# A change to a kernel

A Trainium2 kernel in Tile. Each change is traced through the code before it is run; then its result is given, and at the end why.

## The inputs

From the reference program:

~~~python
D_MODEL = 1024
BATCH = 1
SEQ = 256
DEPTH = 1
N_HEADS = 8
QK_NOPE_DIM = 64
QK_ROPE_DIM = 32
V_HEAD_DIM = 64
Q_LORA_RANK = 384
KV_LORA_RANK = 256
ROPE_BASE = 10000.0
Q_BLOCK = 128
QK_DIM = QK_NOPE_DIM + QK_ROPE_DIM
ATTN_WIDTH = N_HEADS * V_HEAD_DIM
CONV_CHANNELS = 512
CONV_KERNEL = 31
N_GROUPS = 4
EXPERTS_PER_GROUP = 8
TOP_K_IN_GROUP = 2
D_EXPERT = 128
EPS = 1e-6
SPLIT_POINTS = tuple(int(v) for v in np.cumsum([Q_LORA_RANK, KV_LORA_RANK, QK_ROPE_DIM, 2 * CONV_CHANNELS]))
IN_COLS = Q_LORA_RANK + KV_LORA_RANK + QK_ROPE_DIM + 2 * CONV_CHANNELS + 2 * D_MODEL
DEPTH_2 = 2
CHUNK = 64
N_MIXERS = 2
GDN_QK_HEADS = 8
GDN_V_HEADS = 16
GDN_HEAD_DIM = 128
GDN_QK_WIDTH = GDN_QK_HEADS * GDN_HEAD_DIM
GDN_V_WIDTH = GDN_V_HEADS * GDN_HEAD_DIM
GDN_CONV_CH = 2 * GDN_QK_WIDTH + GDN_V_WIDTH
GDN_IN_WIDTH = GDN_CONV_CH + GDN_V_WIDTH + 2 * GDN_V_HEADS
CONV_WIDTH = 4
FOX_HEADS = 16
FOX_HEAD_DIM = 64
FOX_WIDTH = FOX_HEADS * FOX_HEAD_DIM
def setup_inputs(seed=0):
    out = dict(first_inputs(seed))
    for name, value in second_inputs(seed + 1).items():
        if name != "x":
            out[name + "_2"] = value
    return out
def setup_inputs(seed=0):
    import zlib
    import numpy as np
    out = dict(_drawn_inputs(seed))
    spreads = {}
    factors = {'ada_b': 3.096,
     'norm1_g': 8.0,
     'norm2_g': 5.966,
     'q_norm_g': 8.0,
     'kv_norm_g': 8.0,
     'conv_b': 8.0,
     'conv_ln_g': 8.0,
     'conv_ln_b': 8.0,
     'router_group_b': 8.0,
     'router_expert_b': 8.0,
     'final_norm_g': 2.706,
     'ada_b_2': 3.192,
     'a_norm_w_2': 3.118,
     'b_qn_w_2': 8.0,
     'b_kn_w_2': 8.0,
     'b_f_bias_2': 27.64}
    for name, (base, spread) in spreads.items():
        noise = np.random.default_rng([zlib.crc32(name.encode()), seed]).standard_normal(out[name].shape)
        drawn = base * np.exp(spread * noise) if base else spread * noise
        out[name] = __import__('jax').numpy.asarray(drawn.astype(out[name].dtype))
    for name, factor in factors.items():
        out[name] = (out[name] * factor).astype(out[name].dtype)
    return out
~~~

## The kernel

This version passes the check below. Parts that the changes do not touch are left out, as marked.

~~~python
import math
from contextlib import ExitStack
from types import SimpleNamespace
import numpy as np
import concourse.bacc as bacc
import concourse.bass as bass
import concourse.tile as tile
from concourse import mybir
from concourse.bass_utils import run_bass_kernel_spmd
F = mybir.dt.float32
R = mybir.dt.float32r
B16 = mybir.dt.bfloat16
# ... lines 13 to 130 left out
        while self.q and (j is None or j in self.q):
# ... lines 132 to 136 left out
class Kern:
    def __init__(self, tc, ctx, inp, out, taps=None):
        self.tc, self.nc, self.ctx, self.inp, self.out, self.taps = tc, tc.nc, ctx, inp, out, taps
        self.const = ctx.enter_context(tc.tile_pool(name="const", bufs=1))
        self.wp = ctx.enter_context(tc.tile_pool(name="weights", bufs=1))
        self.sm = ctx.enter_context(tc.tile_pool(name="small", bufs=2))
        self.res = ctx.enter_context(tc.tile_pool(name="resid", bufs=1))
        self.dr = ctx.enter_context(tc.tile_pool(name="rows", bufs=4, space=bass.MemoryType.DRAM))
        self.ps = ctx.enter_context(tc.tile_pool(name="psum", bufs=1, space=PSUM))
        self.NR, self.NH = 4, 4
# ... lines 147 to 154 left out
        if self.taps is None or name not in self.taps:
# ... lines 156 to 204 left out
    def vec_load(self, rows_list):
        nc = self.nc
        n = sum(r.shape[0] for r in rows_list)
        raw = self.sm.tile([n, 128], F, name="vecraw", bufs=2)
        o = 0
        for r in rows_list:
            nc.sync.dma_start(raw[o:o + r.shape[0], :], r)
            o += r.shape[0]
        return raw
    def vec_turn(self, raw, name):
        nc = self.nc
        n = raw.shape[0]
        p = self.ptp()
        nc.tensor.transpose(p[:, :n], raw, self.ident[:n, :n])
# ... lines 219 to 221 left out
    def wdma(self, w2d, k0, kn, n0, n):
        raw = self.wp.tile([128, 2048], F, name="raw", bufs=self.NR)
        v = raw[:, :kn * n].rearrange("p (k n) -> p k n", k=kn)
# ... lines 225 to 234 left out
    def wpieces(self, w2d, ka, kb, n0, n, hl=None):
# ... lines 236 to 246 left out
        def hi(pc, v, ks, i):
            if i == 0:
                kn = pc[1]
                pair = hl() if hl else [self.wp.tile([128, 2048], R, name="hl", bufs=self.NH) for _ in range(2)]
# ... lines 251 to 264 left out
    def gemm_tok_g(self, h, ko, w2d, n0, n, evac, psum=None):
# ... lines 266 to 269 left out
        def body():
            nc, pieces = self.nc, st["pc"]
            hh, hl = h
# ... lines 273 to 280 left out
            for t, (k0, kn, whi, wlo) in order:
                for k in range(kn):
                    kk = k0 + k
                    a = hh[:, kk, t * 128:(t + 1) * 128]
                    b = hl[:, kk, t * 128:(t + 1) * 128]
# ... lines 286 to 300 left out
    def gemm_wide(self, h, ko, w2d, n0, evac, n=256, step=8):
        pts = []
        def make(ka, kb):
# ... lines 304 to 307 left out
            def body():
# ... lines 309 to 311 left out
                hh, hl = h
                (k0, kn, whi, wlo), = st["pc"]
                cost = 0.0
                for t in range(2):
                    for k in range(kn):
                        kk = k0 + k
                        a = hh[:, kk, t * 128:(t + 1) * 128]
                        b = hl[:, kk, t * 128:(t + 1) * 128]
# ... lines 320 to 331 left out
    def gemm_tok_m(self, h, ko, w2d, n0, n, evac, i0, hl=None):
        st = {}
        def load():
            st["pc"], todo = self.wpieces(w2d, 0, ko, n0, n, hl)
# ... lines 336 to 352 left out
    def gemm_parts(self, h, ko, w2d, n0, evac, parts, hl=None):
        st, pts = {}, {}
        def make(i, ts, ka, kb):
            def load():
                if i:
                    return []
                st["pc"], todo = self.wpieces(w2d, 0, ko, n0, 256, hl)
# ... lines 360 to 377 left out
    def gemm_feat_g(self, h, ko, w2d, n0, n, evac):
# ... lines 379 to 382 left out
        def body():
            nc, pieces = self.nc, st["pc"]
            hh, hl = h
            cost = 0.0
            for bp in range(n // 256):
                p = self.pmm().rearrange("p (b t) -> p b t", b=2)
                for b in range(2):
                    c0 = bp * 256 + b * 128
                    for k0, kn, whi, wlo in pieces:
                        for k in range(kn):
# ... lines 393 to 395 left out
                            nc.tensor.matmul(p[:, b, :], wa, hl[:, kk, :], start=False, stop=False)
# ... lines 397 to 415 left out
    def ada_load(self, w2d, ci, tiles=None):
        wv = w2d.rearrange("(p j) n -> p j n", j=8)
        out = []
        for hf in range(2):
            if tiles:
                raw = tiles(hf) if callable(tiles) else tiles[hf]
            elif hf and self.second:
                raw = self.ring(4, "raw4", F, 2048)
            else:
                raw = self.wp.tile([128, 2048], F, name="raw", bufs=self.NR)
            v = raw.rearrange("p (j n) -> p j n", j=4)
# ... lines 427 to 460 left out
    def ada_send(self, part, r0, ci, out, hf, strided):
        nc = self.nc
        q = self.ada_q or nc.scalar
        d = self.dr.tile([4, 512], F, name="part")
        q.dma_start(d, part[0:128:32, :])
        sl = slice(64 * hf, 64 * hf + 64)
# ... lines 467 to 484 left out
    def row_put(self, cols):
# ... lines 486 to 490 left out
        d = self.dr.tile([1024], F, name="row")
# ... lines 492 to 604 left out
    def rope_tables(self, keep, pos):
# ... lines 606 to 609 left out
        for nm, src, n in (("c", pc, 2), ("r", prow, 256)):
            if n == 2:
                hi_i, lo_i = [pool.tile([128, 2], I32, name=f"p{i}") for i in "hl"]
                hi_f, lo_f = [pool.tile([128, 2], F, name=f"pf{i}") for i in "hl"]
# ... lines 614 to 683 left out
    def block1a(self):
        nc, tc, inp, feed = self.nc, self.tc, self.inp, self.feed
        const = self.const
        with tc.tile_pool(name="p1", bufs=1) as pool, tc.manual_schedule(engines=MANUAL):
# ... lines 688 to 697 left out
            x = self.res.tile([128, 2, 1024], F, name="x")
# ... lines 699 to 771 left out
    def block1_rest(self, pool, U, x, h, crep, u, ql, kvl, qss, kss, gq, gk, vraw, craw):
# ... lines 773 to 793 left out
        def spare():
            return [self.ring(2 + i, f"hl{i}", R, 2048) for i in range(2)]
# ... lines 796 to 889 left out
        feed.finish(guq[1])
        feed.side(rope(qv[:, :, :, 64:96], qv[:, :, :, 64:96], 8), 2.0)
        feed.finish(adas[0])
        feed.pops, feed.lead = 1, 2
        for i in range(8):
            last = gate(i)
            feed.add(last, adas[2 + i])
        feed.finish(ga1)
        gt1, rowd = U("gt1r", "T0", 1024), []
        feed.chain((30.0, lambda: rowd.append(self.row_put(cols["gt1"]))), (10.0, lambda: self.row_get(rowd[0], gt1)))
        self.tap("q", q)
        self.tap("k", k)
        ah = U("ah", "T1", 4, 256, dt=R)
        al = U("al", "T2", 4, 256, dt=R)
        def turned(hd, qk, p):
            nc.scalar.activation(qk, p, AF.Copy)
        def group(i, po, rs):
            of = pool.tile([128, 2, 256], F, name="of1", tag="A2", bufs=3)
            nc.vector.reciprocal(rs, rs)
            nc.vector.tensor_tensor(of.rearrange("p t (h d) -> p t h d", h=4), po,
                                    rs[:, :, :, None].to_broadcast([128, 2, 4, 64]), OP.mult)
            def turn():
                p = self.ptp().rearrange("p (k t) -> p k t", k=2)
                for b in range(2):
                    for t in range(2):
                        nc.tensor.transpose(p[:, b, t * 128:(t + 1) * 128], of[:, t, 128 * b:128 * b + 128], ident)
                sl = slice(2 * i, 2 * i + 2)
                nc.scalar.activation(ah[:, sl, :], p, AF.Copy)
                nc.vector.tensor_sub(al[:, sl, :], p, ah[:, sl, :].bitcast(F))
                done.add(i)
            feed.later(turn, 4.0)
        s2, s3 = [[o[:, i] for i in range(4)]
                  for o in [o.rearrange("p s (a n) -> p s a n", a=2)
                            for o in (self.ring(2, "pp", F, 4, 512), self.ring(3, "qk", F, 4, 512))]]
        self.attend(pool, 8, 96, lambda t, hd: (qv[:, t, hd, :], k[:, t, hd, :]), turned,
                    lambda t: (self.maskb[:, t, :], 0), 2, 96.0 ** -0.5, lambda kt, hd: v[:, kt, hd, :],
                    group, self.ATT1_STEP, slots={"P": s2[:3], "qkT": s3[:3], "PT": [s2[3], s3[3]]})
        yh = U("yh", "H0", 8, 256, dt=R)
        yl = U("yl", "H1", 8, 256, dt=R)
        uh = U("u_hi", "T4", 4, 256, dt=R)
        ul = U("u_lo", "T5", 4, 256, dt=R)
        def wo(i):
            def ev(bp, p):
                sl = slice(4 * i + 2 * bp, 4 * i + 2 * bp + 2)
                nc.vector.tensor_mul(gates[0][:, sl, :], p, gates[0][:, sl, :])
            return self.gemm_feat_g((ah, al), 4, inp["w_o_attn"][0], 512 * i, 512, ev)
        def wc(i):
            def ev(bp, p):
                s0 = 4 * i + 2 * bp
                sl = slice(s0, s0 + 2)
                t2 = pool.tile([128, 2, 256], F, name="yt", tag="A2", bufs=3)
                nc.vector.tensor_mul(t2, p, gates[1][:, sl, :])
                nc.vector.tensor_add(t2, gates[0][:, sl, :], t2)
                nc.scalar.activation(yh[:, sl, :], t2, AF.Copy)
# ... lines 944 to 949 stand in the diff
                for t in range(2):
                    yt = pool.tile([128, 256], F, name="yg", tag="A2", bufs=3)
# ... lines 952 to 957 stand in the diff
        xt, lgp = [], []
        def copy(i):
            xt[i] = (xt[i], self.sm.tile([128, 2, 256], F, name="hft", bufs=2))
            nc.vector.tensor_copy(xt[i][1], xt[i][0])
        def route(i):
            if not lgp:
                lgp.extend(self.ptp()[:, :36] for _ in range(2))
            for k in range(2):
                for t in range(2):
                    nc.tensor.matmul(lgp[t], xt[i][1][:, k, t * 128:(t + 1) * 128], self.rw[:, 2 * i + k, :],
                                     start=i + k == 0, stop=i + k == 4)
        def router():
            a2, b2 = const.tile([128, 8], F, name="a2"), cols["b2"]
            nc.vector.scalar_tensor_tensor(a2, cols["sc2"], 1.0, self.g2, op0=OP.add, op1=OP.mult)
            self.a2s = const.tile([128, 8], F, name="a2s")
            self.b2s = cols["b2s"]
            nc.vector.scalar_tensor_tensor(self.a2s, cols["sc2s"], 1.0, self.g2s, op0=OP.add, op1=OP.mult)
            p = self.ptp()[:, :36]
            for k in range(8):
                nc.tensor.matmul(p, b2[:, k:k + 1].to_broadcast([128, 128]), self.rw[:, k, :],
                                 start=k == 0, stop=k == 7)
            nc.vector.tensor_add(self.rb, p, self.rb)
            nc.vector.tensor_tensor(self.rw, self.rw, a2[:, :, None].to_broadcast([128, 8, 36]), OP.mult)
        self.mods = [self.ada2(0, 2 + j, lambda hf, j=j: self.ring(2 * j + hf, "adam", F, 2048),
                               self.crep2b if j else None) for j in range(2)]
        def load():
            self.mods[1].todo = self.mods[1].load()
            return []
        ahead = Job(load, lambda: iter(()), split=False)
        two = [wo(0), wo(1), wc(0), wc(1), self.mods[0], w2(0), w2(1), ahead, w2(2), w2(3)]
        feed.hold = two[0]
        feed.ahead, feed.lead = self.AHEAD, 0
        feed.add(*two)
        feed.exhaust(conv)
        pm = self.ptp()[:, :256]
        for b in range(4):
            nc.tensor.matmul(pm, self.ones, cv[:, b, :], start=b == 0, stop=b == 3)
        mu = U("mu", "T5", 256)
        nc.scalar.activation(mu, pm, AF.Copy, scale=1.0 / 512)
        sq = U("csq", "T3", 4, 256)
        for b in range(4):
            nc.vector.tensor_sub(cv[:, b, :], cv[:, b, :], mu)
            nc.scalar.activation(sq[:, b, :], cv[:, b, :], AF.Square)
        feed.until(lambda: feed.q[0] is two[0] and done == {0, 1})
        for i in range(2):
            nc.scalar.activation(gates[i], gates[i], AF.Sigmoid)
        feed.hold = None
        feed.run(1.2)
        pv_ = self.ptp()
        for t in range(2):
            for b in range(4):
                nc.tensor.matmul(pv_[:, t:t + 1], sq[:, b, t * 128:(t + 1) * 128], self.ones[:, 0:1],
                                 start=b == 0, stop=b == 3)
        var = pool.tile([128, 2], F, name="cvar")
# ... lines 1012 to 1045 left out
            for t in range(2):
                for a, src in enumerate(qk_of(t, hd)):
                    nc.tensor.transpose(p[:, a, t * 128:(t + 1) * 128], src, ident)
            turned(hd, qk, p)
            st[hd]["qk"] = qk
        def score(hd):
            qk = st[hd]["qk"]
            s = self.ptp().rearrange("p (t k) -> p t k", t=2)
            for t in range(2):
                m, c0 = mask(t)
                nc.tensor.matmul(s[:, t, :nks[t]], qk[:, 0, t * 128:(t + 1) * 128], qk[:, 1, :nks[t]],
                                 start=True, stop=False)
                nc.tensor.matmul(s[:, t, c0:c0 + m.shape[-1]], self.identb, m, start=False, stop=True)
            nb = self.sm.tile([128, 2], F, name="snb", bufs=6)
            P = st[hd]["P"] = slots["P"][hd % 3] if slots else pool.tile([128, 2, 256], F, name="P", bufs=3)
            if nks[0] == 256:
                nc.vector.reduce_max(nb, s, axis=AX.X)
            else:
                for t in range(2):
                    nc.vector.reduce_max(nb[:, t:t + 1], s[:, t, :nks[t]], axis=AX.X)
            nc.vector.tensor_scalar(nb, nb, -scale, None, op0=OP.mult)
            for t in range(2):
                nc.scalar.activation(P[:, t, :nks[t]], s[:, t, :nks[t]], AF.Exp, scale=scale, bias=nb[:, t:t + 1],
                                     accum_out=rs[:, hd // 4, t, hd % 4:hd % 4 + 1])
        def pturn(hd):
            P = st[hd]["P"]
            pt = self.ptp().rearrange("p (k q) -> p k q", k=2)
            for kt, t in pairs:
                nc.tensor.transpose(pt[:, kt, t * 128:(t + 1) * 128], P[:, t, kt * 128:(kt + 1) * 128], ident)
            PT = slots["PT"][hd % 2] if slots else pool.tile([128, 2, 256], F, name="PT", bufs=2)
            if full == 2:
                nc.scalar.activation(PT, pt, AF.Copy)
            else:
                nc.scalar.activation(PT[:, 0, :], pt[:, 0, :], AF.Copy)
                nc.vector.tensor_copy(PT[:, 1, 128:], pt[:, 1, 128:])
            st[hd]["PT"] = PT
        def weigh(hd):
            i, j = hd // 4, hd % 4
            if j == 0:
                st[hd]["po"] = self.ptp().rearrange("p (t h d) -> p t h d", t=2, h=4)
            po, PT = st[4 * i]["po"], st[hd]["PT"]
            for t in range(2):
                kts = range(nks[t] // 128)
                for kt in kts:
                    nc.tensor.matmul(po[:, t, j], PT[:, kt, t * 128:(t + 1) * 128], v_of(kt, hd),
                                     start=kt == 0, stop=kt == kts[-1])
            if j == 3:
                group(i, po, rs[:, i])
        self.staged(n, (turn, score, pturn, weigh), step)
    def staged(self, n, stages, us):
        m = len(stages)
        for r in range(n + m - 1):
            for j in range(m):
                if 0 <= r - j < n:
# ... lines 1100 to 1107 stand in the diff
    DQ = "0000"
    SEQ = ["k0 k1 k2 k3", "z0 z1 v0 b0 v1 b1 z2 z3 b2 v2", "v4 v5 v6 z4 v7 z5 z6 z7", "b3 v3"]
    REST, LO_ALL = 2, True
    GATES = (2, 3)
    TURN_WAIT = (2.0, 2.0, 8.0)
    READ2, FIN2, QA = 5.0, 9.0, 1
    READ, FIN, AHEAD, ROUTE = 9.0, 9.0, 5, 2.0
    def ffn1(self, pool, nt, xs, c0, gu, wslot, x="", groups=None):
        nc, b = self.nc, 1
        M = 32 * nt
        pg = self.ptp()[:, :256]
        for ss, k in [(ss, k) for ss in (groups or [range(nt)]) for k in range(8)]:
            for s in ss:
                nc.tensor.matmul(pg[32 * s:32 * s + 32, :], xs[:, k, c0 + 32 * s:c0 + 32 * s + 32],
                                 gu[s][:, :, k * 128:(k + 1) * 128], start=k == 0, stop=k == 7)
        sg = pool.tile([128, 128], F, name="esg" + x, bufs=b)
        nc.scalar.activation(sg[:M], pg[:M, 0:128], AF.Silu)
        hid = pool.tile([128, 128], F, name="ehid" + x, bufs=b)
        nc.vector.scalar_tensor_tensor(hid[:M], pg[:M, 128:256], wslot[:M], sg[:M], op0=OP.mult, op1=OP.mult)
        return hid
    def ffn_turn(self, pool, nt, hid, x=""):
        nc = self.nc
        M = 32 * nt
        pt = self.ptp()
        nc.tensor.transpose(pt[:, :M], hid[:M, :], self.ident[:M, :M])
        hT = pool.tile([128, 128], F, name="ehT" + x, bufs=1)
        nc.vector.tensor_copy(hT[:, :M], pt[:, :M])
        return hT
    def ffn2(self, pool, nt, hT, dn, x=""):
        nc = self.nc
        M = 32 * nt
        out = []
        for n in range(2):
            py = self.ptp() if n else self.pmm()
            sl = slice(n * 512, (n + 1) * 512)
            for s in range(nt):
                nc.tensor.matmul(py[32 * s:32 * s + 32, :], hT[:, 32 * s:32 * s + 32], dn[s][n],
                                 start=True, stop=True)
            yh = pool.tile([128, 512], R, name="eyh", bufs=2)
            yl = self.sm.tile([128, 512], R, name="eyl", tag="hft", bufs=2)
            ys = self.sm.tile([128, 512], F, name="eys", tag="part", bufs=1)[:M]
            nc.vector.tensor_mul(ys, py[:M], self.gt2[:M, sl])
            nc.scalar.activation(yh[:M], ys, AF.Copy)
            nc.vector.tensor_sub(yl[:M], ys, yh[:M].bitcast(F))
            out.append((yh, yl))
        return out
    def ffn3(self, nt, ys, acc, first, last, PT, ns=(0, 1)):
        nc = self.nc
        M = 32 * nt
        for n in ns:
            yh, yl = ys[n]
            for t in range(2):
                w = PT[:M, t * 128:(t + 1) * 128]
                nc.tensor.matmul(acc[t][n], w, yh[:M], start=first, stop=False)
                nc.tensor.matmul(acc[t][n], w, yl[:M], start=False, stop=last)
    def one_hots(self, pool, iota, c0, n, slot, wk, x="x", pf=None):
# ... lines 1164 to 1217 left out
    def dyn_index(self, pool, j, tag):
# ... lines 1219 to 1221 left out
        i2 = pool.tile([128, 32], F, name="dind2" + tag)
        nc.vector.scalar_tensor_tensor(i2, self.oend, float(j), ind, op0=OP.is_gt, op1=OP.mult)
        r = pool.tile([128, 2], F, name="dr" + tag)
        nc.vector.tensor_mul(ind, i2, self.eio)
        nc.vector.reduce_sum(r[:, 0:1], ind, axis=AX.X)
        nc.vector.reduce_sum(r[:, 1:2], i2, axis=AX.X)
        nc.vector.tensor_scalar(r[:, 0:1], r[:, 0:1], 128.0, self.pidf, op0=OP.mult, op1=OP.add)
        nc.vector.tensor_scalar(r[:, 1:2], r[:, 1:2], -65536.0, 65536.0, op0=OP.mult, op1=OP.add)
        idx = pool.tile([128, 1], I32, name="didx" + tag)
        nc.vector.tensor_add(idx, r[:, 0:1], r[:, 1:2])
        return idx
    def dyn_load(self, idxs, gu, dd):
        nc, inp = self.nc, self.inp
        for d in gu + [dd]:
            nc.gpsimd.memset(d, 0.0)
        gv = inp["expert_w_gate"].rearrange("l g e (p j) f -> (l g e p) (j f)", j=8)
        uv = inp["expert_w_up"].rearrange("l g e (p j) f -> (l g e p) (j f)", j=8)
        dv = inp["expert_w_down"].rearrange("l g e f d -> (l g e f) d")
        for j, idx in enumerate(idxs):
            for dst, src in ((gu[j][:, 0, :], gv), (gu[j][:, 1, :], uv), (dd[:, j, :], dv)):
                nc.gpsimd.indirect_dma_start(out=dst, out_offset=None, in_=src,
                                             in_offset=bass.IndirectOffsetOnAxis(ap=idx[:, 0:1], axis=0),
                                             bounds_check=32 * 128 - 1, oob_is_err=False)
        return gu, [[dd[:, j, 512 * n:512 * n + 512] for n in range(2)] for j in range(len(idxs))]
    def moe_consts(self):
        nc, inp, c = self.nc, self.inp, self.const
        self.g2s = c.tile([128, 8], F, name="g2s")
        nc.sync.dma_start(self.g2s, inp["norm2_g"][0].rearrange("(p j) -> p j", j=8))
        self.rw = c.tile([128, 8, 36], F, name="rw")
        nc.sync.dma_start(self.rw[:, :, 0:32], inp["router_expert_w"][0].rearrange("(k p) n -> p k n", p=128))
        nc.sync.dma_start(self.rw[:, :, 32:36], inp["router_group_w"][0].rearrange("(k p) n -> p k n", p=128))
        self.rb = c.tile([128, 36], F, name="rb")
        nc.sync.dma_start(self.rb[:, 0:32], bcast(inp["router_expert_b"][0], 128))
        nc.sync.dma_start(self.rb[:, 32:36], bcast(inp["router_group_b"][0], 128))
        eio = self.sm.tile([128, 32], F, name="eio", tag="hft", bufs=2)
        nc.gpsimd.iota(eio, pattern=[[1, 32]], base=0, channel_multiplier=0,
                       allow_small_or_imprecise_dtypes=True)
        self.n512, self.iom, self.rev = [c.tile([128, n], dt, name=nm) for nm, n, dt in
                                         (("n512", 128, B16), ("iom", 32, F), ("rev", 32, F))]
        nc.vector.tensor_scalar(self.n512, self.identb, -512.0, None, op0=OP.mult)
        nc.vector.tensor_scalar(self.iom, eio, -512.0, None, op0=OP.add)
        nc.vector.tensor_scalar(self.rev, eio, -1.0, 32.0, op0=OP.mult, op1=OP.add)
    def moe(self, x):
        nc, tc, inp, feed = self.nc, self.tc, self.inp, self.feed
        with tc.tile_pool(name="p2", bufs=1, reuse_waits="tile") as pool:
            made = {}
            def T(name, *shape, dt=F):
                if name not in made:
                    made[name] = pool.tile([128] + list(shape), dt, name=name)
                return made[name]
            gate = inp["expert_w_gate"].rearrange("l g e (p j) f -> (l g e) p (j f)", j=8)
            up = inp["expert_w_up"].rearrange("l g e (p j) f -> (l g e) p (j f)", j=8)
            down = inp["expert_w_down"].rearrange("l g e f d -> (l g e) f d")
# ... lines 1275 to 1291 stand in the diff
                elif q == 7:
                    nc.sync.dma_start(by_columns(e), down[28:32, :, 512 * (s - 4):512 * (s - 4) + 512]
                                      .rearrange("e f d -> f e d"))
                else:
                    s2 = 4 * q + 2 * (s - 4)
                    nc.sync.dma_start(e, down[s2:s2 + 2].rearrange("e f d -> f e d"))
            def by_columns(e):
                return e.rearrange("p a n -> p (a n)").rearrange("p (e n) -> p e n", e=4)
            def ahead(q):
                for i in range(6 * q, 6 * q + 6):
                    if i not in loaded:
                        eload(i)
            def spare():
                if not extra:
                    extra.extend(ering(t) for t in ("r1", "raw"))
                return extra
            def quad(q):
                ahead(q)
                e = [loaded[6 * q + s] for s in range(6)]
                if q == 7:
                    return e[:4], [[by_columns(o)[:, s] for o in e[4:]] for s in range(4)]
                return e[:4], [[e[4 + s // 2][:, s % 2, 512 * n:512 * n + 512] for n in range(2)] for s in range(4)]
            with tc.manual_schedule(engines=MOE_MANUAL):
                def own(name, *shape, dt=F, bufs=1):
                    return [pool.tile([128] + list(shape), dt, name=name, bufs=bufs) for _ in range(bufs)][0]
                self.xnp = [T(n, 2, 8, 128, dt=R) for n in ("xnh", "xnl")]
                hot = own("hot", 2, 288, dt=R)
                own("PTs", 256, dt=R, bufs=2)
                own("eyh", 512, dt=R, bufs=2)
                own("xs8", 8, 32)
                OH = T("OH", 2, 2, 32)
                T("e2", 2, 32)
                for t in ("ex0", "ex1", "ex2", "ex3"):
                    made[t] = ering(t)
                own("xs", 8, 256)
                self.gt2 = T("gt2r", 1024)
                for n in ("esg", "ehid", "ehT"):
                    own(n, 128)
                for n in ("oh1q", "oh2q", "so", "rks"):
                    T(n, 2, 32)
                tio, iota = T("tio", 256, dt=B16), T("iota", 32)
                made["ex4"] = ering("ex4")
                feed.add(self.mods[1])
                for k, i in enumerate(self.EFIRST):
                    if k == 5:
                        nc.sync.dma_start(self.gt2, bcast(self.gt2d, 128))
                    eload(i)
            iom, rev, n512 = self.iom, self.rev, self.n512
            tid = T("tid", 2)
            for o, pat, b, m in ((iota, [[1, 32]], 0, 0), (tid, [[128, 2]], 1, 1), (tio, [[1, 256]], 1, 0)):
                nc.gpsimd.iota(o, pattern=pat, base=b, channel_multiplier=m, allow_small_or_imprecise_dtypes=True)
            self.eio = iota[:, 0:32]
            xp = pool.tile([128, 2, 8, 128], F, name="xs", bufs=1)
            rows = [x[:, t].rearrange("q (p j) -> q j p", j=8) for t in range(2)]
            for t in range(2):
                nc.gpsimd.tensor_copy(xp[:, t, :, 0:96], rows[t][:, :, 0:96])
            with tc.manual_schedule(engines=MOE_MANUAL | {ET.DVE}):
                warm = T("warm", 1)
                nc.gpsimd.memset(warm, 0.0)
                nc.scalar.activation(warm, warm, AF.Exp)
                for t in range(2):
                    nc.scalar.activation(xp[:, t, :, 96:128], rows[t][:, :, 96:128], AF.Copy)
                r = self.rstd_parts(self.ssq4, 1024)
                lg = T("lg", 2, 36)
                for t in range(2):
                    nc.vector.scalar_tensor_tensor(lg[:, t, :], self.lgp[t], r[:, t:t + 1], self.rb,
                                                   op0=OP.mult, op1=OP.add)
                self.tap("lg", lg)
                def first_max(src, m, n, name, op=OP.is_equal, oh=None):
                    eq = T(name + "q", 2, n)
                    mr = T(name + "r", 2)
                    for t in range(2):
                        nc.vector.scalar_tensor_tensor(eq[:, t, :], src[:, t, :], m[:, t:t + 1], rev[:, 0:n],
                                                       op0=OP.is_equal, op1=OP.mult)
                    nc.vector.reduce_max(mr, eq, axis=AX.X)
                    oh = T(name, 2, n) if oh is None else oh
                    nc.vector.tensor_tensor(oh, rev[:, None, 0:n].to_broadcast([128, 2, n]),
                                            mr[:, :, None].to_broadcast([128, 2, n]), op)
                    return oh
                gl = lg[:, :, 32:36]
                gm = T("gm", 2)
                nc.vector.reduce_max(gm, gl, axis=AX.X)
                ge = T("ge", 2, 4)
                nc.vector.tensor_tensor(ge, gl, gm[:, :, None].to_broadcast([128, 2, 4]), OP.subtract)
                nc.scalar.activation(ge, ge, AF.Exp)
                nc.scalar.activation(self.crep2b, self.crep2, AF.Copy)
                for t in range(2):
                    nc.scalar.activation(self.xnp[0][:, t], xp[:, t], AF.Copy, scale=r[:, t:t + 1])
                ohg = first_max(gl, gm, 4, "ohg", OP.not_equal)
                lm4 = T("lm", 2, 4, 8)
                nc.vector.scalar_tensor_tensor(lm4, ohg[:, :, :, None].to_broadcast([128, 2, 4, 8]), NEG,
                                               lg[:, :, 0:32].rearrange("p t (g e) -> p t g e", g=4),
                                               op0=OP.mult, op1=OP.add)
                lm = lm4.rearrange("p t g e -> p t (g e)")
                m1 = T("m1", 2)
                nc.vector.reduce_max(m1, lm, axis=AX.X)
                oh1 = first_max(lm, m1, 32, "oh1", oh=OH[:, 0])
                e2 = T("e2", 2, 32)
                nc.vector.scalar_tensor_tensor(e2, oh1, NEG, lm, op0=OP.mult, op1=OP.add)
                mx2 = T("mx2", 2)
                nc.vector.reduce_max(mx2, e2, axis=AX.X)
                dd = T("dd", 2)
                nc.vector.tensor_sub(dd, mx2, m1)
                nc.scalar.activation(dd, dd, AF.Exp)
                nc.scalar.activation(warm, warm, AF.Silu)
                self.ada_q = nc.gpsimd
                feed.run(100.0)
                self.ada_q = None
                oh2 = first_max(e2, mx2, 32, "oh2", oh=OH[:, 1])
                mm = T("mm2", 2, 32, dt=B16)
                nc.vector.tensor_add(mm, oh1, oh2)
                prk = self.ptp()
                rk = prk[:, 0:64].rearrange("p (t e) -> p t e", t=2)
                cnt_ = prk[:, 64:96]
                for t in range(2):
                    nc.tensor.matmul(rk[:, t], n512, mm[:, t], start=True, stop=False)
                    if t:
                        nc.tensor.matmul(rk[:, 1], self.onesb, mm[:, 0], start=False, stop=False)
                    nc.tensor.matmul(rk[:, t], self.tribf, mm[:, t], start=False, stop=True)
# ... lines 1411 to 1416 left out
            with tc.manual_schedule(engines=MOE_MANUAL):
# ... lines 1418 to 1474 left out
                self.moe_loop(pool, x, iota, iom, rk, wk, hot, at, bw, tio, overflow, etile, quad, ahead, spare)
# ... lines 1476 to 1480 left out
    def moe_loop(self, pool, x, iota, iom, rk, wk, hot, at, bw, tio, overflow, etile, quad, ahead, spare):
# ... lines 1482 to 1485 left out
        xs[8] = pool.tile([128, 8, 32], F, name="xs8", bufs=1)
        ws8 = pool.tile([128, 1], F, name="ws8")
        def pair(m):
            xp = pool.tile([128, 8, 256], F, name="xs", bufs=1)
            xs[2 * m], xs[2 * m + 1] = xp[:, :, 0:128], xp[:, :, 128:256]
            n, outs = 256, [(xp, 0, 256)]
            if m == 1:
                n, outs = 288, outs + [(xs[8], 256, 288)]
            self.gather(hot, n, outs, m == 0)
            if m < 3:
                self.picks(hot, iom, rk, m + 1)
        def weights(i):
            q = order[i]
            if q < 8:
                st[q]["w"] = quad(q)
            if q == 2:
                gu, dn = [etile()], etile()[:, 0:1, :]
                st[8]["w"] = self.dyn_load(late["didx"], gu, dn)
        def s1(i):
            q = order[i]
            s = st[q]
            s["nt"] = 4 if q < 8 else 1
            s["hid"] = self.ffn1(pool, s["nt"], xs[q], 0, s["w"][0], self.slots[:, 8 + q:9 + q] if q < 8 else ws8,
                                 groups=[(0, 1), (2, 3)] if i == 8 else None)
        def s2(i):
            s = st[order[i]]
            s["y"] = self.ffn2(pool, s["nt"], s["hT"], s["w"][1])
        def turn(i):
            s = st[order[i]]
            s["hT"] = self.ffn_turn(pool, s["nt"], s["hid"])
        def side(i):
            q = order[i]
            PT = st[q]["PT"] = pool.tile([128, 256], R, name="PTs", bufs=2)
            if q < 8:
                nc.vector.tensor_scalar(PT, tio, self.slots[:, q:q + 1], None, op0=OP.is_equal)
            else:
                self.slot_side(pool, late["pw"], 0, 32, PT, ws8)
        def s3(i, *ns):
            q = order[i]
            s = st[q]
            self.ffn3(s["nt"], s["y"], self.acc, i == 0, i == 8, s["PT"], ns)
        weights(0)
        pair(0)
        p = self.ptp()[:, :16]
        for k in range(2):
            for t in range(2):
                for g in range(4):
                    nc.tensor.matmul(p[32 * g:32 * g + 32], at[:, k, t], bw[:, k, t, g], start=k + t == 0, stop=k + t == 2)
        self.slots = pool.tile([128, 16], F, name="slots")
        nc.vector.tensor_copy(self.slots, p)
        acc = self.acc = [[self.pmm(), self.ptp()] for _ in range(2)]
        side(0)
        tot, late["slots"], late["didx"] = overflow()
        late["pw"], _ = self.one_hots(pool, iota, 0, 32, late["slots"], wk, "8", hot[:, :, 256:288])
        s1(0)
        weights(1)
        for i in range(9):
            if i == 0:
                s1(1)
                turn(0)
            else:
                if i > 1:
                    s1(i)
                else:
                    pair(1)
                s3(i - 1, 0)
                turn(i)
                s3(i - 1, 1)
            if i in (1, 4):
                feed.round()
            if i == 2:
                rv = nc.values_load(tot[0:1, 0:1], min_val=0, max_val=16)
                tc.mark_branch_hint_location('spill', 'LikelyTaken', sorted(MANUAL, key=str))
            if 0 < i < 8:
                weights(i + 1)
            if i in (2, 3):
                ahead(i + 2)
            if i < 8:
                side(i + 1)
            if i in (4, 6):
                pair((i + 1) // 2)
            if i == 4:
                self.spill(pool, rv, late["slots"], wk, iota, x, acc, spare)
            s2(i)
            if i in (0, 4, 5):
                ahead({0: 3, 4: 6, 5: 7}[i])
        s3(8, 0, 1)
    def spill(self, pool, rv, slots, wk, iota, x, acc, spare):
        nc, tc = self.nc, self.tc
        def tiles(j):
            with tc.If(rv > j, label="spill" if j == 1 else None):
                pwx, pfx = self.one_hots(pool, iota, 32 * j, 32, slots, wk)
                gux, dnx = spare()
                dnx = dnx[:, 0:1, :]
                self.dyn_load([self.dyn_index(pool, j, "m")], [gux], dnx)
                wsx = pool.tile([128, 1], F, name="wsx", bufs=1)
                PTx = self.const.tile([128, 256], R, name="PTx", tag="crep1", bufs=1)
                xsx = pool.tile([128, 8, 32], F, name="xsx", tag="xs8", bufs=1)
                self.slot_side(pool, pwx, 0, 32, PTx, wsx)
                self.gather_few(pfx, xsx)
                hT = self.ffn_turn(pool, 1, self.ffn1(pool, 1, xsx, 0, [gux], wsx), "x")
                ys = self.ffn2(pool, 1, hT, [[dnx[:, 0, 512 * n:512 * n + 512] for n in range(2)]], "x")
                self.ffn3(1, ys, acc, False, False, PTx)
                if j < 15:
                    tiles(j + 1)
        tiles(1)
    def join(self, U, acc, x, gf, mid):
        nc = self.nc
        ss = self.sm.tile([128, 2, 2, 2], F, name="jss", bufs=1)
        xg = U("xg", "P0", 2, 1024)
        gf, junk = gf[:, 0:1024], gf[:, 1024:2048].bitcast(B16).rearrange("p (a n) -> p a n", a=2)
        for n in range(2):
            sl = slice(512 * n, 512 * n + 512)
            for t in range(2):
# ... lines 1600 to 1643 left out
    def ada2(self, i, j, tiles=None, crep=None):
# ... lines 1645 to 1661 left out
    def block2_setup(self):
# ... lines 1663 to 1677 left out
        raw = self.vec_load([inp["a_conv_w_2"][0].rearrange("t (b c) -> (t b) c", c=128)])
        def turn():
            self.aconv = self.vec_turn(raw, "aconv")
            nc.vector.tensor_scalar(self.qw[0:64], self.qw[0:64], kw[0:64], 0.125, op0=OP.mult, op1=OP.mult)
        self.feed.later(turn, 40.0)
    def layer_a(self, acc, x):
        tc, nc = self.tc, self.nc
        with tc.tile_pool(name="p3", bufs=1, reuse_waits="tile") as pool, \
                tc.tile_pool(name="p3d", bufs=1, space=bass.MemoryType.DRAM) as dram, \
# ... lines 1687 to 1691 left out
    def gdn(self, pool, dram, acc, x):
# ... lines 1693 to 1799 left out
        xg, dg, resid = self.join(U, acc, x, gf, mid)
# ... lines 1801 to 1950 left out
        TX = self.wp.tile([128, 32, 64], F, name="TX", tag="raw", bufs=self.NR)
# ... lines 1952 to 2138 left out
        def silu(p, sl, tl, n, then=None, wait=0.4):
# ... lines 2140 to 2190 left out
    def layer_b(self, x):
        tc = self.tc
        with tc.tile_pool(name="p4", bufs=1, reuse_waits="tile") as pool, \
                tc.manual_schedule(engines=MANUAL):
            self.fox(pool, x)
    def fox(self, pool, x):
# ... lines 2197 to 2200 left out
        h = [pool.tile([128, 8, 256], R, name="h4" + n, tag="h" + n, bufs=1) for n in "hl"]
# ... lines 2202 to 2237 left out
        of = pool.tile([128, 4, 2, 256], F, name="of", tag="X", bufs=1)
# ... lines 2239 to 2273 left out
        xg = []
        def proj(i, parts, hl=None):
            sl = slice(256 * i, 256 * i + 256)
            def ev(t, p):
                y = self.sm.tile([128, 512], F, name="yg", tag="hft", bufs=2)[:, 0:256]
                nc.vector.tensor_mul(y, p, gate[:, sl])
                nc.vector.tensor_add(x[:, t, sl], x[:, t, sl], y)
                nc.scalar.activation(y, x[:, t, sl], AF.Square, accum_out=self.ssq4[:, t, i:i + 1])
                eng = nc.vector if i == 3 else nc.gpsimd
                eng.tensor_tensor(xg[0][:, t, sl], x[:, t, sl], gout[:, sl], OP.mult)
                if i == 3:
                    final(t)
            return self.gemm_parts((oh, ol), 8, inp["b_w_out_2"][0], 256 * i, ev, parts, hl)
        def final(t):
            ss = self.sm.tile([128, 1], F, name="fss")
            nc.vector.reduce_sum(ss, self.ssq4[:, t], axis=AX.X)
            r = self.rstd(ss, 1.0 / 1024, 1)
            for c, eng in ((slice(0, 512), nc.vector), (slice(512, 1024), nc.scalar)):
                o = xg[0][:, t, c]
                if eng is nc.vector:
                    eng.tensor_scalar(o, o, r, None, op0=OP.mult)
                else:
                    eng.activation(o, o, AF.Copy, scale=r)
                nc.sync.dma_start(self.out[0, t * 128:(t + 1) * 128, c], o)
        ja, jb = [proj(i, [((0, 1), 0, 6), ((0, 1), 6, 8)]) for i in range(2)]
        jc, jd = [proj(i, [((0,), 0, 6), ((0,), 6, 8), ((1,), 0, 8)],
                       lambda t=t: [pool.tile([128, 2048], R, name=n + "w", tag=n, bufs=1) for n in t])
                  for i, t in ((2, ("hh", "hl")), (3, ("qa", "ka")))]
        out = [ja[0], jb[0], jc[0], ja[1], jb[1], jc[1], jd[0], jd[1], jc[2], jd[2]]
        feed.add(*out)
        feed.hold = out[0]
        self.attend(pool, 16, 66, lambda t, hd: (qa[:, t, hd, :], ka[:, t, hd, :]), turned,
                    lambda t: (self.causb, 128 * t), 1, 1.0, lambda kt, hd: v[:, kt, 64 * hd:64 * hd + 64],
                    group, self.ATT2_STEP, need)
        feed.ahead, feed.far = 6, True
        feed.prime()
        gate_mul(3, nc.vector)
        feed.until(lambda: len(split) == 3)
        self.row_get(fx.row, gate)
        feed.run(100.0)
        gate_turn(3)
        feed.due, feed.hold = 0.0, None
        xg.append(pool.tile([128, 2, 1024], F, name="xg4", tag="X", bufs=1))
        feed.finish()
class Tiles:
    def __init__(self, tiles):
        self.tiles = tiles
    def __getitem__(self, ix):
        p, k, t = ix
        return self.tiles[k // 4][p, k % 4, t]
def build(tc, inp, out, taps=None, stop=None):
    with ExitStack() as ctx:
        kern = Kern(tc, ctx, inp, out, taps)
        kern.constants()
        x = kern.block1a()
        if stop != "1a":
            acc = kern.moe(x)
        if stop not in ("1a", "1"):
            kern.layer_a(acc, x)
            if stop != "2a":
                kern.layer_b(x)
        if taps is not None and stop is not None:
            tc.nc.sync.dma_start(out.rearrange("o (t p) d -> p (o t) d", p=128), x)
def kernel(**inputs):
    nc = bacc.Bacc("TRN2", target_bir_lowering=False, num_devices=1, dynamic_dma_scratch_size=4096)
    arrays, aps = {}, {}
    for name, a in inputs.items():
        a = np.ascontiguousarray(a)
        arrays[f"in_{name}_dram"] = a
        aps[name] = nc.dram_tensor(f"in_{name}_dram", a.shape, mybir.dt.from_np(a.dtype),
                                   kind="ExternalInput").ap()
    out = nc.dram_tensor("out_0_dram", (1, S, D), F, kind="ExternalOutput").ap()
    with tile.TileContext(nc) as tc:
        build(tc, aps, out)
    r = run_bass_kernel_spmd(nc, [arrays], core_ids=[0])
    return r.results[0]["out_0_dram"]
~~~

## The check

Each version is built for the chip and then run in the instruction-level simulator with its race detector on. The run must end, and the outputs must be finite and agree with the reference within bounds. A version can fail by a data race, a semaphore race, a deadlock, NaN or inf, wrong values, a read of memory that it has not written, or a refusal by the build. The simulator fills memory that was never written with NaN and refuses most reads of bytes that still belong to an earlier tile. Tile gives a tile its slot at its first write; tiles of one tag take their slots in the order in which the code first writes them, while other ready work may be reordered; a deadlock over slots is found when the kernel is built.

## Change 1, to the kernel above

~~~diff
--- before.py
+++ after.py
@@ -944,6 +944,7 @@
                 nc.vector.tensor_sub(yl[:, sl, :], t2, yh[:, sl, :].bitcast(F))
             return self.gemm_feat_g((uh, ul), 4, inp["w_conv_out"][0], 512 * i, 512, ev)
         self.ssq4 = const.tile([128, 2, 4], F, name="ssq4")
+        self.xd = self.dr.tile([128, 2, 1024], F, name="xrows", bufs=1)
         def w2(i):
             def ev(p):
                 sl = slice(256 * i, 256 * i + 256)
@@ -952,6 +953,7 @@
                     nc.vector.tensor_mul(yt, p[:, t, :], gt1[:, sl])
                     nc.vector.tensor_add(x[:, t, sl], x[:, t, sl], yt)
                     nc.scalar.activation(yt, x[:, t, sl], AF.Square, accum_out=self.ssq4[:, t, i:i + 1])
+                nc.scalar.dma_start(self.xd[:, :, sl], x[:, :, sl])
                 feed.chain((1.5, lambda: xt.append(self.feat_t(x, 2 * i))), (0.0, lambda: copy(i)),
                            (self.ROUTE, lambda: route(i)))
             return self.gemm_tok_g((yh, yl), 8, inp["w_out"][0], 256 * i, 256, ev)
@@ -1100,8 +1102,8 @@
                     stages[j](r - j)
                     self.feed.run(us)
     ECYC = ["r4", "r0", "r1", "raw", "raw", "raw", "raw", "hl", "ex2", "ex3", "ex4", "ex0",
-            "ex1", "hl", "hl", "hl", "r2", "r3"]
-    EFIRST = [0, 8, 9, 10, 1, 2, 11, 12, 3, 4, 5, 6, 7, 13, 14, 15, 16, 17]
+            "ex1", "hl", "hl", "hl", "r2", "r3", "x"]
+    EFIRST = [0, 8, 9, 10, 1, 2, 11, 12, 3, 4, 5, 6, 7, 13, 14, 15, 16, 17, 18]
     ATT2_STEP, ORDER = 1.35, "a1b2c3"
     M0, NG, POPS = 6.0, 1, 2
     CONV_RATE, ATT1_STEP, LEAD = 1.7, 1.6, 800
@@ -1275,17 +1277,17 @@
             def etile(i=None):
                 if i is None:
                     i, cnt[0] = cnt[0], cnt[0] + 1
-                tag = self.ECYC[i % 18]
+                tag = self.ECYC[i % 19]
                 return made.pop(tag) if tag in made else ering(tag)
             def ering(tag):
-                pl, n = {"raw": (self.wp, self.NR), "hl": (self.wp, self.NH)}.get(
+                pl, n = {"raw": (self.wp, self.NR), "hl": (self.wp, self.NH), "x": (self.res, 1)}.get(
                     tag, (self.rg if tag[0] == "r" else pool, 1))
                 return pl.tile([128, 2048], F, name="ew", tag=tag, bufs=n).rearrange("p (a n) -> p a n", a=2)
-            cnt = [18]
+            cnt = [19]
             loaded, extra = {}, []
             def eload(i):
                 q, s = divmod(i, 6)
-                e = loaded[i] = etile(i if i < 18 else None)
+                e = loaded[i] = etile(i if i < 19 else None)
                 if s < 4:
                     nc.sync.dma_start(e[:, 0, :], gate[4 * q + s])
                     nc.sync.dma_start(e[:, 1, :], up[4 * q + s])
~~~

### Trace

1. The diff by hunk.
 - Hunk 1 adds a DRAM tile `self.xd`, [128, 2, 1024] fp32, from pool `self.dr` ("rows"), tag `xrows`, one buffer.
 - Hunk 2 adds, in `w2(i).ev`, `nc.scalar.dma_start(self.xd[:, :, sl], x[:, :, sl])`, four times, with `sl` = 256*i to 256*i+256.
 - Hunk 3 appends `"x"` to `ECYC` and 18 to `EFIRST`.
 - Hunk 4 changes `% 18` to `% 19`, maps tag `"x"` in `ering` to `(self.res, 1)`, starts `cnt` at 19 and makes `eload` use the fixed index for `i < 19`.
 - No hunk adds a read of `self.xd`, and none alters `x` after `moe`.

2. The DRAM tile. Shape [128, 2, 1024] fp32 is 1 MiB in DRAM. It has its own tag, so it takes no slot of `row` or `part`. Four disjoint column ranges are written, and the source has the same shape [128, 2, 256]. Both sides have partition dim 0 of 128 and the last dim is contiguous. The issuer is the ScalarE queue, where the Trainium skill allows a plain DMA (DMA: Bandwidth & Descriptors). The operand is legal.

3. Is the stored data final? Before the DMA, each `t` does `nc.vector.tensor_add(x[:, t, sl], x[:, t, sl], yt)`, then a Square read on ScalarE. The DMA reads `x` after both adds. It needs VectorE's completion, and Tile tracks that read-after-write on a tile. The copy closes as correct. `self.xd` then has four writers and no reader in the diff; the earlier version had no such name, so no left-out unchanged line reads it either.

4. Tag count. The first row of `ECYC` has r4, r0, r1, four raw, hl, ex2, ex3, ex4, ex0, which is 12. The second row has ex1, three hl, r2, r3, x, which is 7. The total is 19, which matches `% 19`. `EFIRST` lists 0 to 18 once each, 19 entries. `cnt = [19]` makes the next dynamic tile index 19, tag `ECYC[0]` = r4. With 48 expert tiles, indices 19 to 47 come through `etile()`, plus two more for the dynamic weights at q == 2. Index 37 maps to 37 % 19 = 18, tag `x` again. The counting is consistent.

5. Size and tag of the slot. `x = self.res.tile([128, 2, 1024], F, name="x")` is 2*1024*4 = 8192 bytes per partition. `ering("x")` makes `self.res.tile([128, 2048], F, name="ew", tag="x", bufs=1)`, 2048*4 = 8192 bytes. Variable and name are both `x`, so the default tag of the residual tile is `x`. Pool `resid` has `bufs=1`. Both therefore share one slot, and SBUF does not grow. No space question arises.

6. Who holds this slot when `eload(18)` comes? `i = 18` gives `q, s = divmod(18, 6)` = (3, 0). The tile is created by `etile(18)`, tag `x`, `"x" in made` is false, so `ering("x")` runs. Then `nc.sync.dma_start(e[:, 0, :], gate[12])` and `nc.sync.dma_start(e[:, 1, :], up[12])` are its first writes. These sit in `with tc.manual_schedule(engines=MOE_MANUAL)`, in the loop over `self.EFIRST`.

7. Is the residual tile finished by then? In code order the next lines of `moe` say no: `rows = [x[:, t].rearrange(...)]` feeds `nc.gpsimd.tensor_copy(xp[:, t, :, 0:96], rows[t][:, :, 0:96])` and the ScalarE copy of columns 96:128. These reads stand after the load of tile 18. Taken alone they would be reads of the old tile that the new tile's slot must wait for. They need no value from expert tile 18, so if they were the last accesses the slot could still come free, unless queue order stood in the way.

8. Are they the last accesses? `moe_loop(pool, x, ...)` passes `x` on; in the printed part it is only handed to `spill`, whose printed body does not access it. After `moe`, `build` calls `kern.layer_a(acc, x)` with the same handle, and `gdn` calls `self.join(U, acc, x, gf, mid)`. The inside of `join` that uses `x` is left out. Then `kern.layer_b(x)` runs `fox(pool, x)`, whose printed `ev` has `nc.vector.tensor_add(x[:, t, sl], x[:, t, sl], y)`, a Square read of `x[:, t, sl]`, and a multiply into `xg[0]`. These are reads and writes of the original tile object, for all four `i`. Nothing rebinds `x` to a new tile loaded from `self.xd`.

9. Does Tile let the new tile take the slot while the old one still has such accessors? A tile is released by an instruction that depends on all of its accessors. The release of the residual tile thus depends on the `tensor_add` in `fox`. The new `ew` tile with tag `x`, bufs 1, gets its slot at its first write, which is the DMA of `gate[12]`, and this write waits for the release.

10. Can the accessors in `fox` run without that write? Tile 18 belongs to quad 3, and `quad(3)` returns it in `e[:4]` as `gu[0]` for `ffn1`, whose result goes through `ffn2` and `ffn3` into `acc`. The `s3(8, 0, 1)` with `last` true closes `acc` only after all nine rounds. `join` takes `acc`, and layer two follows from it. Every access in `fox` lies downstream of the `gate[12]` DMA. The circle is: DMA of tile 18 waits for the release of `x`; the release waits for `fox`; `fox` waits for `acc`; `acc` waits for the DMA of tile 18.

11. Second closing of the circle. Later DMAs on the same manually ordered sync engine may also stand behind the waiting one, for instance the final stores `nc.sync.dma_start(self.out[...], o)`. So the circle may not depend only on the data path. Would another interleaving break it? No: the data edges hold on any schedule.

12. Could it instead appear as a read of another tile's bytes? That would need the slot to be handed over with accessors of the old tile still to come. Releases depending on every accessor exclude this; if hand-over did happen, the reads of `x` for `xp` would meet expert weights. This is a less likely alternative.

13. Second use of tag `x`. Tile index 37 would need the release of tile 18, whose readers are the matmuls of quad 3. That is an ordinary rotation and would close, but it is never reached.

14. Weighing. The DRAM copy, counts and sizes are sound. The fault is that the residual tile's slot is given to expert tile 18 while the printed lines of `fox` still read and write the residual tile, and the saved copy is never loaded back. The certain and first consequence is a cycle over the single slot of tag `x`, which should be found when the kernel is built. A stale-tile read is the lesser possibility.

Verdict before the run: it deadlocks (chance of passing: 3 in 100).

### Result

The version deadlocked.

~~~text
DeadlockException: Deadlock detected!
Tile ew_2880 (needed by I-2881, InstDMACopy from kernel.py::1292) is waiting for a slot of tag 'x' of pool 'resid' (bufs=1); all of that tag's slots are held by x_124.
If the tiles on a line above must be live at the same time, raise bufs= for their tag or give some of them another tag.
  line 2348, in kernel: with tile.TileContext(nc) as tc:
~~~

## Trying a fix

Steps 8 to 10 found this fault. `x_124` is the residual tile holding the one slot of tag 'x' in 'resid'. `ew_2880`, first written by I-2881, is expert tile 18. `build` must continue with a fresh tile loaded from `kern.xd` after `moe`.

~~~diff
--- before.py
+++ after.py
@@ -2331,4 +2331,6 @@
         if stop != "1a":
             acc = kern.moe(x)
+            x = kern.res.tile([128, 2, 1024], F, name="x", tag="x", bufs=1)
+            tc.nc.sync.dma_start(x, kern.xd)
         if stop not in ("1a", "1"):
             kern.layer_a(acc, x)
~~~

The old residual tile now ends at the copies into `xp`, which need no expert 18, so its slot can come free. The new tile waits only for the last expert tile of tag `x`, and both layers receive it. The left-out lines of `moe` and `moe_loop` could still touch the old tile late, and the shifted expert ring could expose another slot cycle; both seem less likely. Chance of passing: 80 in 100.

The patched version passed the check.

The pass confirms that a fresh residual tile for both layers removes the cycle, with expert 18 still in `EFIRST`; the patched version was not run on a chip. The patch cures the fault and keeps the whole change. The forecast's "waits only for the last expert tile of tag `x`" is too narrow: the load also reads `kern.xd`, so it follows the four stores. Its remark on late uses in `moe` and `moe_loop` guessed at left-out lines.

## Why change 1 failed

The rule is Tile's: with `bufs=1` a tag has one slot, and a tile gives it up only after all its accessors. Before the change the printed lines asked for tag `x` of `self.res` just once, so the residual tile could keep its slot through both layers. `self.xd` preserved the values, but with no reload every later access still belonged to the old tile.

On a chip. The build stops while the instructions are being ordered, so no program exists and nothing reaches a chip.

The trace in hindsight. The verdict was right, and steps 8 to 10 decided it. The recounts of steps 4 and 5 hold: 12 + 7 = 19 tags, 37 % 19 = 18, and 8192 bytes for either tile. The result settles the doubt of step 12: the slot was never handed over, so no stale read arises. Step 11 rested on the left-out definition of `MOE_MANUAL` for its queue argument, and its example is false as a second closing: the final stores read `xg[0]`, and no printed access of `x` waits for them, so their place behind the load closes no circle. The data circle of step 10 needs neither. Step 8 rightly left the inside of `join` open. Step 7 left open whether queue order alone would block the early load; the patched version builds with that load in place, so it does not. The same pass bears out step 13: the second use of the tag closes as a rotation.

To carry over. When a change lends a long-lived tile's only slot to another tile after saving the contents to DRAM, look for the reload and follow the old handle through every later call. If a remaining access depends on work that needs the new tile, the slot can never come free.
